# A change to a kernel

A Trainium2 kernel in Tile for eight cores. Each change is traced through the code before it is run; then its result is given, and at the end why.

## The inputs

From the reference program:

~~~python
D_MODEL = 1024
BATCH = 1
SEQ = 1024
DEPTH = 1
GDN_HEADS = 4
GDN_HEAD_DIM = 128
GDN_WIDTH = GDN_HEADS * GDN_HEAD_DIM
GDN_CONV = 4
GDN_CHUNK = 64
DIL_HEADS = 8
DIL_HEAD_DIM = 64
DIL_WIDTH = DIL_HEADS * DIL_HEAD_DIM
DIL_PATTERNS = ((128, 1), (512, 4), (2048, 16))
BAND_BLOCK = 128
MIX_WIDTH = GDN_WIDTH + DIL_WIDTH
IN_COLS = 3 * GDN_WIDTH + GDN_WIDTH + 2 * GDN_HEADS + 3 * DIL_WIDTH
D_FF = 2816
FFN_CONV = 3
EPS = 1e-6
kernel_name = "hymba_gdn_dilated_convffn"
_drawn_inputs = setup_float32
def setup_float32(seed: int = 0) -> dict:
    key = jax.random.key(0)
    ks = jax.random.split(key, 14)
    f32 = jnp.float32
    x = jax.random.normal(ks[0], (BATCH, SEQ, D_MODEL), f32)
    norm1_w = 1.0 + 0.02 * jax.random.normal(ks[1], (DEPTH, D_MODEL), f32)
    w_in = jax.random.normal(ks[2], (DEPTH, D_MODEL, IN_COLS), f32) * D_MODEL ** -0.5
    conv_qkv_w = jax.random.normal(ks[3], (DEPTH, GDN_CONV, 3 * GDN_WIDTH), f32) * GDN_CONV ** -0.5
    a_log = jnp.log(jax.random.uniform(ks[4], (DEPTH, GDN_HEADS), f32, 1.0, 16.0))
    dt = jnp.exp(jax.random.uniform(ks[5], (DEPTH, GDN_HEADS), f32, math.log(1e-3), math.log(1e-1)))
    dt_bias = dt + jnp.log(-jnp.expm1(-dt))
    gdn_norm_w = 1.0 + 0.02 * jax.random.normal(ks[6], (DEPTH, GDN_HEAD_DIM), f32)
    w_out = jax.random.normal(ks[7], (DEPTH, MIX_WIDTH, D_MODEL), f32) * MIX_WIDTH ** -0.5
    norm2_w = 1.0 + 0.02 * jax.random.normal(ks[8], (DEPTH, D_MODEL), f32)
    w_up = jax.random.normal(ks[9], (DEPTH, D_MODEL, 2 * D_FF), f32) * D_MODEL ** -0.5
    ffn_conv_w = jax.random.normal(ks[10], (DEPTH, FFN_CONV, 2 * D_FF), f32) * FFN_CONV ** -0.5
    w_down = jax.random.normal(ks[11], (DEPTH, D_FF, D_MODEL), f32) * D_FF ** -0.5
    final_norm_w = 1.0 + 0.02 * jax.random.normal(ks[12], (D_MODEL,), f32)
    return {"x": x, "norm1_w": norm1_w, "w_in": w_in, "conv_qkv_w": conv_qkv_w,
            "a_log": a_log, "dt_bias": dt_bias, "gdn_norm_w": gdn_norm_w, "w_out": w_out,
            "norm2_w": norm2_w, "w_up": w_up, "ffn_conv_w": ffn_conv_w, "w_down": w_down,
            "final_norm_w": final_norm_w}
def setup_float32(seed=0):
    import zlib
    import numpy as np
    out = dict(_drawn_inputs(seed))
    spreads = {}
    factors = {'norm1_w': 3.633, 'gdn_norm_w': 6.476, 'norm2_w': 12.03, 'final_norm_w': 8.342}
    for name, (base, spread) in spreads.items():
        noise = np.random.default_rng([zlib.crc32(name.encode()), seed]).standard_normal(out[name].shape)
        drawn = base * np.exp(spread * noise) if base else spread * noise
        out[name] = __import__('jax').numpy.asarray(drawn.astype(out[name].dtype))
    for name, factor in factors.items():
        out[name] = (out[name] * factor).astype(out[name].dtype)
    return out
def setup_inputs():
    return {k: jnp.asarray(v).astype(jnp.bfloat16) for k, v in setup_float32(0).items()}
~~~

## The kernel

This version passes the check below.

~~~python
import numpy as np
import ml_dtypes
from concourse import bass, mybir
from concourse.kernels.custom_comms.mesh import tile_mesh_allgather_device, tile_mesh_alltoall_device
BF = mybir.dt.bfloat16
F32 = mybir.dt.float32
ACT = mybir.ActivationFunctionType
OP = mybir.AluOpType
GROUPS = [list(range(8))]
NC1 = 5
def input_shard_spec():
    return {}
def _consts():
    p = np.arange(128)[:, None]
    f = np.arange(128)[None, :]
    ident = (p == f).astype(np.float32)
    ones = np.ones((128, 128), np.float32)
    levels = []
    for e in range(7):
        s = 1 << e
        levels.append(((p // (2 * s) == f // (2 * s)) & ((p // s) % 2 == 0) & ((f // s) % 2 == 1)).astype(np.float32))
    def strip_block(d, transposed):
        q, k = (f, p) if transposed else (p, f)
        dist = 128 * d + q - k
        c = (dist <= 128).astype(np.float32) + ((dist % 4 == 0) & (dist <= 512)) + (dist % 16 == 0)
        c = np.where(dist >= 0, c, 0)
        return np.where(c > 0, np.log(np.maximum(c, 1)), -1e30).astype(np.float32)
    s1 = np.concatenate([strip_block(d, False) for d in range(7, -1, -1)], 1)
    s2 = np.concatenate([strip_block(d, True) for d in range(8)], 1)
    small = np.concatenate([ident, ones, -ident], 1).astype(ml_dtypes.bfloat16)
    lev = np.concatenate(levels, 1).astype(ml_dtypes.bfloat16)
    strips = np.concatenate([s1, s2], 1).astype(ml_dtypes.bfloat16)
    tri = (f >= p).astype(np.float32)
    dec = np.where(f >= p, 0.0, -1e30).astype(np.float32)
    f32c = np.concatenate([tri, dec], 1).astype(np.float32)
    flags = np.zeros((8, 128, 4), np.float32)
    for c in range(8):
        flags[c, :, 0] = c % 2
        flags[c, :, 1] = 1 - c % 2
    return small, lev, strips, f32c, flags
def kernel(tc, ins, outs):
    nc = tc.nc
    V, A, G, T, SP = nc.vector, nc.scalar, nc.gpsimd, nc.tensor, nc.sync
    pid = nc.partition_id()
    h = pid // 2
    half = pid % 2
    c_small, c_lev, c_strips, c_f32, c_flags = _consts()
    d_small = nc.inline_tensor(c_small, name="c_small")
    d_lev = nc.inline_tensor(c_lev, name="c_lev")
    d_strips = nc.inline_tensor(c_strips, name="c_strips")
    d_f32 = nc.inline_tensor(c_f32, name="c_f32")
    d_flags = nc.inline_tensor(c_flags, name="c_flags")
    x = ins["x"][0]
    w_in = ins["w_in"][0].rearrange("(k p) f -> p k f", p=128)
    P = tc.alloc_tile_pool(name="persist", bufs=1, side="left")
    wo = P.tile([128, 8, 1024], BF, name="wo")
    wu1 = P.tile([128, 8, 2, NC1 * 256], BF, name="wu1")
    cs = P.tile([128, 384], BF, name="cs")
    ident, ones, nident = cs[:, 0:128], cs[:, 128:256], cs[:, 256:384]
    xres = P.tile([128, 8, 130], BF, name="xres")
    fw = P.tile([128, 1024], BF, name="fw")
    prm = P.tile([128, 32], F32, name="prm")
    fcw = P.tile([128, 3, 44], F32, name="fcw")
    eps = P.tile([128, 2], F32, name="eps")
    recv = P.tile([128, 8, 260], BF, name="recv")
    V.memset(eps[:, 0:1], 1e-6)
    V.memset(eps[:, 1:2], -0.5 * float(np.log(128.0)))
    Q = tc.alloc_tile_pool(name="ph1b", bufs=1, side="left")
    Z = tc.alloc_tile_pool(name="ph1a", bufs=1, side="right")
    PS = tc.alloc_tile_pool(name="ps", bufs=1, space=bass.MemoryType.PSUM)
    def bank(name, dt=F32, tag="b"):
        return PS.tile([128, 512 if dt == F32 else 1024], dt, name=name, tag=tag, bufs={"b": 6, "d": 2}[tag])
    def dbank(name, dt=F32):
        return bank(name, dt, "d")
    def after(a, b):
        dep = mybir.DependencyInfo(mybir.DependencyClass.NoSync, mybir.DependencyReason.SCHED_ONLY)
        tc.add_manual_dep(a.ins, b.ins.name, dep, reason="table order")
        return a
    xT = Z.tile([128, 8, 1040], BF, name="xT")
    W = Z.tile([128, 4, 8, 128], BF, name="W")
    Wd = Z.tile([128, 8, 3, 64], BF, name="Wd")
    Wba = Z.tile([128, 8, 8], BF, name="Wba")
    raw1 = Z.tile([16, 128], BF, name="raw1")
    raw2 = Z.tile([13, 128], BF, name="raw2")
    rawf = Z.tile([44, 3, 128], BF, name="rawf")
    flg = Q.tile([128, 4], F32, name="flg")
    lev = Q.tile([128, 7, 128], BF, name="lev")
    strips = Q.tile([128, 2, 1024], BF, name="strips")
    f32c = Q.tile([128, 2, 128], F32, name="f32c")
    tri, dec = f32c[:, 0, :], f32c[:, 1, :]
    ab = Z.tile([128, 2], BF, name="ab")
    onef = Z.tile([1, 4], F32, name="onef")
    for k in range(8):
        SP.dma_start(out=xT[:, k, 16:1040], in_=x[:, k * 128 : (k + 1) * 128], transpose=True)
    A.dma_start(out=raw1[0:8, :], in_=ins["norm1_w"][0].rearrange("(a b) -> a b", b=128))
    A.dma_start(out=cs[:], in_=d_small[:, :])
    for s in (1, 0):
        A.dma_start(out=W[:, s, :, :], in_=w_in[:, :, bass.ds(h * 128 + s * 512, 128)])
    nle = A.preload_act_table_set("natural_log_exp_and_others")
    G.dma_start(out=raw1[8:16, :], in_=ins["norm2_w"][0].rearrange("(a b) -> a b", b=128))
    G.dma_start(out=Wba[:], in_=w_in[:, :, 2048:2056])
    for s in range(3):
        G.dma_start(out=raw2[4 * s : 4 + 4 * s, :], in_=ins["conv_qkv_w"][0][:, bass.ds(h * 128 + s * 512, 128)])
    G.dma_start(out=raw2[12:13, :], in_=ins["gdn_norm_w"][:, :])
    G.dma_start(out=flg[:], in_=d_flags[bass.ds(pid, 1), :, :].rearrange("o p f -> (o p) f"))
    G.dma_start(out=ab[:, 0:1], in_=ins["a_log"][:, bass.ds(h, 1)].to_broadcast([128, 1]))
    G.dma_start(out=ab[:, 1:2], in_=ins["dt_bias"][:, bass.ds(h, 1)].to_broadcast([128, 1]))
    pay = Q.tile([128, 9, 260], BF, name="pay")
    G.memset(pay[:], 0.0)
    V.memset(xT[:, :, 0:16], 0.0)
    V.memset(onef[:], 1.0)
    for s in (2, 3):
        SP.dma_start(out=W[:, s, :, :], in_=w_in[:, :, bass.ds(h * 128 + s * 512, 128)])
    for s in range(3):
        SP.dma_start(out=Wd[:, :, s, :], in_=w_in[:, :, bass.ds(2056 + s * 512 + pid * 64, 64)])
    SP.dma_start(out=f32c[:], in_=d_f32[:, :].rearrange("p (a b) -> p a b", a=2))
    SP.dma_start(out=lev[:], in_=d_lev[:, :].rearrange("p (a b) -> p a b", a=7))
    SP.dma_start(out=strips[:], in_=d_strips[:, :].rearrange("p (a b) -> p a b", a=2))
    SP.dma_start(out=rawf[:], in_=ins["ffn_conv_w"][0].rearrange("t (f p) -> f t p", p=128))
    prev = []
    def bulk(out, in_):
        d = SP.dma_start(out=out, in_=in_)
        prev.append(d)
        if len(prev) > 2:
            dep = mybir.DependencyInfo(mybir.DependencyClass.Sync, mybir.DependencyReason.DATA)
            tc.add_manual_dep(d.ins, prev[-3].ins.name, dep, reason="two weight loads in flight")
    wo_src = ins["w_out"][0].rearrange("(k p) f -> p k f", p=128)
    for c in range(4):
        bulk(wo[:, 2 * c : 2 * c + 2, :], wo_src[:, 2 * c : 2 * c + 2, :])
    wu_src = ins["w_up"][0].rearrange("(k p) f -> p k f", p=128)
    for c in range(NC1):
        for o in range(2):
            bulk(wu1[:, :, o, c * 256 : (c + 1) * 256], wu_src[:, :, o * 2816 + c * 256 : o * 2816 + (c + 1) * 256])
    n1, n2 = prm[:, 0:8], prm[:, 8:16]
    wz = Z.tile([128, 512], BF, name="wz")
    V.memset(wz[:], 0.0)
    dm = dbank("dm")
    for i in range(34):
        T.matmul(dm[:, 0:256], wz[:, 0:128], wz[:, 0:256], start=True, stop=True)
    tp = dbank("tp_prm", BF)
    T.transpose(tp[:, 0:16], raw1[:, :], ident[0:16, 0:16])
    V.tensor_copy(prm[:, 0:16], tp[:, 0:16])
    dg = Z.tile([128, 12, 128], BF, name="dg")
    xg = Z.tile([128, 8, 512], BF, name="xg")
    xh = Z.tile([128, 8, 4], BF, name="xh")
    Ws = Z.tile([128, 8, 192], BF, name="Ws")
    pg = [bank(f"pg{i}") for i in range(4)]
    pba = bank("pba")
    SS = [None, None]
    sadds = {}
    pe = []
    oth = 1 - half
    for k in range(8):
        xgi = V.tensor_scalar(xg[:, k, :], xT[:, k, bass.ds(half * 512 + 16, 512)], n1[:, k : k + 1], None, OP.mult)
        if k >= 3:
            after(xgi, sadds[k - 2])
        for o in range(2):
            sq = Z.tile([128, 512], BF, name=f"sq{o}", bufs=4)
            A.activation(sq[:], xT[:, k, bass.ds((half if o == 0 else oth) * 512 + 16, 512)], ACT.Square)
            if k == 0:
                SS[o] = sq
            else:
                S2 = Z.tile([128, 512], BF, name=f"S{o}", bufs=2)
                sadds[k] = V.tensor_tensor(S2[:], SS[o][:], sq[:], OP.add)
                SS[o] = S2
        for i in (1, 0):
            pe.append(T.matmul(pg[i][:], W[:, i, k, :], xg[:, k, :], start=(k == 0), stop=(k == 7)))
        for n in range(4):
            pbi = T.matmul(
                pba[:, 8 * n : 8 * n + 8], xg[:, k, n * 128 : (n + 1) * 128], Wba[:, k, :],
                start=(k == 0 and n == 0), stop=(k == 7), skip_group_check=True,
            )
        if k == 3:
            tp2 = dbank("tp_prm2", BF)
            T.transpose(tp2[:, 0:13], raw2[:, :], ident[0:13, 0:13])
            after(V.tensor_copy(prm[:, 16:29], tp2[:, 0:13]), sadds[3])
            for i in (1, 0, 2):
                for t in range(4):
                    G.tensor_scalar(dg[:, 4 * i + t, :], ident, prm[:, 16 + 4 * i + t : 17 + 4 * i + t], None, OP.mult)
        pe.append(pbi)
    dv = [sadds[7]]
    dv.append(V.tensor_tensor(xh[:, :, 0:3], xT[:, :, 525:528], n1.unsqueeze(2).to_broadcast([128, 8, 3]), OP.mult))
    G.tensor_copy(xres[:], xT[:, :, bass.ds(pid * 128 + 14, 130)])
    psr = dbank("psr")
    for n in range(4):
        T.matmul(psr[:, n : n + 1], SS[0][:, n * 128 : (n + 1) * 128], ones[:, 0:1], start=True, stop=True)
    T.matmul(psr[:, 4:7], ones, SS[1][:, 509:512], start=True, stop=True)
    for n in range(4):
        T.matmul(psr[:, 7 + n : 8 + n], SS[1][:, n * 128 : (n + 1) * 128], ones[:, 0:1], start=True, stop=True)
    psg = dbank("psg")
    pe.append(T.matmul(psg[:], ones, SS[0][:], start=True, stop=True))
    lnr = Z.tile([128, 12], F32, name="lnr")
    rsr = Z.tile([128, 12], F32, name="rsr")
    A.activation(lnr[:, 0:11], psr[:, 0:11], ACT.Ln, bias=eps[:, 0:1], scale=1.0 / 1024)
    A.activation(rsr[:, 0:11], lnr[:, 0:11], ACT.Exp, scale=-0.5)
    rs_own, rs_h = rsr[:, 0:4], rsr[:, 4:7]
    lnt = Q.tile([128, 512], F32, name="lnt", tag="f", bufs=2)
    rs_g = Z.tile([128, 512], F32, name="rs_g")
    A.activation(lnt[:], psg[:], ACT.Ln, bias=eps[:, 0:1], scale=1.0 / 1024)
    A.activation(rs_g[:], lnt[:], ACT.Exp, scale=-0.5)
    rs_bc = Z.tile([128, 1024], F32, name="rs_bc")
    rs_row = Z.tile([128, 8], F32, name="rs_row")
    pso = dbank("pso")
    T.matmul(pso[:], ones, SS[1][:], start=True, stop=True)
    lno = Q.tile([128, 512], F32, name="lno", tag="f", bufs=2)
    sm = Q.tile([128, 80], F32, name="sm")
    abf, ea = sm[:, 0:2], sm[:, 2:3]
    u, ba = sm[:, 8:16], sm[:, 16:24]
    g, gcs, kes, ge, gam, sh = (sm[:, 24 + 4 * i : 28 + 4 * i] for i in range(6))
    V.tensor_copy(abf, ab[:])
    A.activation(ea, abf[:, 0:1], ACT.Exp)
    dv.append(V.tensor_copy(sm[:, 48:80], pba[:, 0:32]))
    for i in range(1, len(dv)):
        after(dv[i], dv[i - 1])
    bav = sm[:, 48:80].rearrange("p (n c) -> p n c", n=4)
    V.tensor_tensor(ba[:, 0:4], bav[:, :, bass.ds(h, 1)].rearrange("p n o -> p (n o)"), rs_own, OP.mult)
    V.tensor_tensor(ba[:, 4:8], bav[:, :, bass.ds(h + 4, 1)].rearrange("p n o -> p (n o)"), rs_own, OP.mult)
    V.tensor_scalar(ba[:, 4:8], ba[:, 4:8], abf[:, 1:2], None, OP.add)
    V.tensor_scalar(u[:, 0:4], ba[:, 0:4], -1.0, 80.0, OP.mult, OP.min)
    V.scalar_tensor_tensor(u[:, 4:8], ba[:, 4:8], -1.0, ba[:, 4:8], OP.mult, OP.min)
    A.activation(u, u, ACT.Exp)
    lnu = A.activation(u, u, ACT.Ln, bias=1.0)
    A.activation(lno[:], pso[:], ACT.Ln, bias=eps[:, 0:1], scale=1.0 / 1024)
    rso = A.activation(rs_bc[:, bass.ds(oth * 512, 512)], lno[:], ACT.Exp, scale=-0.5)
    silu_set = after(after(A.preload_act_table_set("silu_and_others"), lnu), rso)
    G.tensor_copy(rs_bc[:, bass.ds(half * 512, 512)], rs_g[:])
    G.tensor_copy(rs_row[:, bass.ds(half * 4, 4)], rs_own)
    G.tensor_copy(rs_row[:, bass.ds(oth * 4, 4)], rsr[:, 7:11])
    V.scalar_tensor_tensor(g, ba[:, 4:8], 0.0, u[:, 4:8], OP.max, OP.add)
    V.tensor_scalar(g, g, ea, -1.0, OP.mult, OP.mult)
    gw = Z.tile([128, 4, 128], F32, name="gw")
    cin = Z.tile([128, 3, 515], BF, name="cin")
    act3 = Q.tile([128, 3, 512], BF, name="act3")
    silus = []
    cins = {}
    pbh = bank("pbh")
    def project(i):
        for k in range(8):
            pe.append(T.matmul(pg[i][:], W[:, i, k, :], xg[:, k, :], start=(k == 0), stop=(k == 7)))
    def conv(i):
        for k in range(8):
            pe.append(T.matmul(pbh[:, 4 * i : 4 * i + 3], W[:, i, k, :], xh[:, k, 0:3], start=(k == 0), stop=(k == 7)))
        V.scalar_tensor_tensor(cin[:, i, 0:3], pbh[:, 4 * i : 4 * i + 3], flg[:, 0:1], rs_h, OP.mult, OP.mult)
        cins[i] = V.tensor_tensor(cin[:, i, 3:515], pg[i][:], rs_g[:], OP.mult)
        pc = bank("pc")
        for t in range(4):
            pe.append(T.matmul(pc[:], dg[:, 4 * i + t, :], cin[:, i, t : t + 512], start=(t == 0), stop=(t == 3)))
        silus.append(after(A.activation(act3[:, i, :], pc[:], ACT.Silu), silu_set))
    project(2)
    conv(1)
    project(3)
    zt = Z.tile([128, 512], BF, name="zt")
    szw = Q.tile([128, 512], BF, name="szw")
    conv(0)
    V.tensor_tensor(zt[:], pg[3][:], rs_g[:], OP.mult)
    silus.append(after(A.activation(szw[:], zt[:], ACT.Silu), silu_set))
    V.tensor_copy(gw[:], g.unsqueeze(2).to_broadcast([128, 4, 128]))
    conv(2)
    for i in range(1, len(pe)):
        after(pe[i], pe[i - 1])
    nle = A.preload_act_table_set("natural_log_exp_and_others")
    for q in silus:
        after(nle, q)
    pgc = bank("pgc")
    T.matmul(pgc[:, 0:4], tri, g, start=True, stop=True)
    pgb = bank("pgb")
    for n in range(4):
        T.matmul(pgb[:, n * 128 : (n + 1) * 128], gw[:, n, :], tri, start=True, stop=True)
    V.tensor_copy(gcs, pgc[:, 0:4])
    V.tensor_tensor(sh, gcs, u[:, 0:4], OP.add)
    kq = Q.tile([128, 4, 2, 128], BF, name="kq")
    for j, i in ((0, 1), (1, 0)):
        sqk = Q.tile([128, 512], BF, name="sqk", tag="h", bufs=4)
        sqi = V.tensor_tensor(sqk[:], act3[:, i, :], act3[:, i, :], OP.mult)
        pss = bank("pss")
        pssi = T.matmul(pss[:], ones, sqk[:], start=True, stop=True)
        l2 = Q.tile([128, 512], F32, name="l2", tag="f", bufs=2)
        after(A.activation(l2[:], pss[:], ACT.Ln, bias=eps[:, 0:1]), nle)
        r2 = Q.tile([128, 512], BF, name="r2", tag="h", bufs=4)
        if j == 0:
            A.activation(r2[:], l2[:], ACT.Exp, scale=-0.5)
        else:
            r2i = A.activation(r2[:], l2[:], ACT.Exp, scale=-0.5, bias=eps[:, 1:2])
        V.tensor_tensor(kq[:, :, j, :], act3[:, i, :].rearrange("p (n t) -> p n t", n=4), r2[:].rearrange("p (n t) -> p n t", n=4), OP.mult)
    for k in range(8):
        after(V.tensor_scalar(Ws[:, k, :], Wd[:, k, :, :].rearrange("p a b -> p (a b)"), n1[:, k : k + 1], None, OP.mult), cins[0])
    pd = [dbank(f"pd{i}") for i in range(2)]
    for i in (0,):
        for k in range(8):
            pdi = T.matmul(pd[i][:], Ws[:, k, 0:128], xT[:, k, 16 + i * 512 : 528 + i * 512], start=(k == 0), stop=(k == 7))
            if k == 0:
                after(pdi, pssi)
    E = Q.tile([128, 4, 128], F32, name="E")
    for n in range(4):
        es = V.scalar_tensor_tensor(E[:, n, :], pgb[:, n * 128 : (n + 1) * 128], sh[:, n : n + 1], dec, OP.subtract, OP.add)
        after(es, sqi)
    pgl = pgb[:].rearrange("p (n t) -> p n t", n=4)[:, :, 127]
    V.tensor_tensor(kes, pgl, sh, OP.subtract)
    after(A.activation(E[:], E[:], ACT.Exp), r2i)
    after(A.activation(kes, kes, ACT.Exp), r2i)
    after(A.activation(ge, pgl, ACT.Exp), r2i)
    after(A.activation(gam, gcs, ACT.Exp), r2i)
    gam_bc = Q.tile([128, 512], BF, name="gam_bc")
    after(A.activation(gam_bc[:], pgb[:], ACT.Exp), r2i)
    LT = Q.tile([128, 4, 2, 128], BF, name="LT")
    for m in range(2):
        pk = bank("pk")
        for i in range(2):
            n = 2 * m + i
            pk_last = T.matmul(pk[:, i * 256 : (i + 1) * 256], kq[:, n, 0, :], kq[:, n, :, :].rearrange("p a b -> p (a b)"), start=True, stop=True)
        V.tensor_tensor(
            LT[:, 2 * m : 2 * m + 2, :, :], pk[:].rearrange("p (n a b) -> p n a b", n=2, a=2),
            E[:, 2 * m : 2 * m + 2, :].unsqueeze(2).to_broadcast([128, 2, 2, 128]), OP.mult,
        )
    rhs = Q.tile([128, 4, 2, 128], BF, name="rhs")
    ke = Q.tile([128, 4, 128], BF, name="ke")
    ptk = bank("ptk", BF)
    ptv = bank("ptv", BF)
    for n in range(4):
        T.transpose(ptk[:, n * 128 : (n + 1) * 128], kq[:, n, 0, :], ident)
        T.transpose(ptv[:, n * 128 : (n + 1) * 128], act3[:, 2, n * 128 : (n + 1) * 128], ident)
    A.activation(rhs[:, :, 0, :], ptv[:, 0:512].rearrange("p (n d) -> p n d", n=4), ACT.Copy)
    for n in range(4):
        A.activation(rhs[:, n, 1, :], ptk[:, n * 128 : (n + 1) * 128], ACT.Copy, scale=gam[:, n : n + 1])
        V.tensor_scalar(ke[:, n, :], ptk[:, n * 128 : (n + 1) * 128], kes[:, n : n + 1], None, OP.mult)
    gI = Q.tile([128, 4, 128], F32, name="gI")
    for n in range(4):
        G.tensor_scalar(gI[:, n, :], ident, ge[:, n : n + 1], None, OP.mult)
    XX = [None, None]
    CT = []
    PX = []
    for s in range(7):
        CT.append(Q.tile([128, 4, 128], BF, name=f"ct{s}"))
    for m in range(2):
        V.tensor_tensor(CT[0][:, 2 * m : 2 * m + 2, :], LT[:, 2 * m : 2 * m + 2, 0, :], lev[:, 0, :].unsqueeze(1).to_broadcast([128, 2, 128]), OP.mult)
    for s in range(1, 7):
        (V if s < 3 else G).tensor_tensor(CT[s][:], LT[:, :, 0, :], lev[:, s, :].unsqueeze(1).to_broadcast([128, 4, 128]), OP.mult)
    def evac_x(m, s):
        xx = Q.tile([128, 2, 2, 128], BF, name=f"xx{s}_{m}", tag=f"xx{m}", bufs=2)
        if s < 6:
            A.activation(xx[:, 0, :, :], PX[m][0][:, 0:256].rearrange("p (a b) -> p a b", a=2), ACT.Copy)
        V.tensor_copy(xx[:, 1, :, :], PX[m][1][:, 0:256].rearrange("p (a b) -> p a b", a=2))
        XX[m] = xx
    for m in range(2):
        pxa, pxb = bank("px"), bank("px")
        PX.append((pxa, pxb))
        for i in range(2):
            sl = slice(i * 128, (i + 1) * 128)
            T.matmul(pxa[:, sl], ident, ident, start=(i == 0), stop=False, skip_group_check=True)
            T.matmul(pxb[:, sl], ident, ident, start=(i == 0), stop=False, skip_group_check=True)
        for i in range(2):
            n = 2 * m + i
            sl = slice(i * 128, (i + 1) * 128)
            T.matmul(pxa[:, sl], CT[0][:, n, :], nident, start=False, stop=True, skip_group_check=True)
        for i in range(2):
            n = 2 * m + i
            sl = slice(i * 128, (i + 1) * 128)
            px_last = T.matmul(pxb[:, sl], nident, CT[0][:, n, :], start=False, stop=True, skip_group_check=True)
        evac_x(m, 0)
    for i in (1,):
        for k in range(8):
            pdi = T.matmul(pd[i][:], Ws[:, k, 0:128], xT[:, k, 16 + i * 512 : 528 + i * 512], start=(k == 0), stop=(k == 7))
            if k == 0:
                after(pdi, pk_last)
    qa = Q.tile([65, 1024], BF, name="qa")
    ka = Q.tile([65, 1024], BF, name="ka")
    V.memset(ka[64:65, :], 1.0)
    for i in range(2):
        sl = slice(i * 512, (i + 1) * 512)
        V.scalar_tensor_tensor(qa[0:64, sl], pd[i][0:64, :], 0.125, rs_bc[0:64, sl], OP.mult, OP.mult)
        V.tensor_tensor(ka[0:64, sl], pd[i][64:128, :], rs_bc[64:128, sl], OP.mult)
    va = Q.tile([128, 8, 128], BF, name="va")
    V.memset(va[:, :, 64:128], 1.0)
    tpf = dbank("tp_fcw", BF)
    for t in range(3):
        T.transpose(tpf[:, t * 64 : t * 64 + 44], rawf[:, t, :], ident[0:44, 0:44])
    V.tensor_copy(fcw[:], tpf[:, 0:192].rearrange("p (t f) -> p t f", t=3)[:, :, 0:44])
    for s in range(1, 7):
        for m in range(2):
            xx = XX[m]
            pt = bank("pt")
            for i in range(2):
                pti = T.matmul(pt[:, i * 128 : (i + 1) * 128], CT[s][:, 2 * m + i, :], xx[:, 0, i, :], start=True, stop=True)
            ts = Q.tile([128, 2, 128], BF, name=f"ts{m}", bufs=2)
            ptv = pt[:, 0:256].rearrange("p (a b) -> p a b", a=2)
            A.activation(ts[:], ptv, ACT.Copy, scale=-1.0)
            for i in range(2):
                if s < 6:
                    T.matmul(PX[m][0][:, i * 128 : (i + 1) * 128], xx[:, 1, i, :], ts[:, i, :], start=False, stop=True, skip_group_check=True)
            for i in range(2):
                T.matmul(PX[m][1][:, i * 128 : (i + 1) * 128], ts[:, i, :], xx[:, 1, i, :], start=False, stop=True, skip_group_check=True)
            evac_x(m, s)
        if s in (1, 3):
            i0 = 4 * (s // 2)
            pvv = dbank("pvv")
            for i in range(i0, i0 + 4):
                for k in range(8):
                    pvi = T.matmul(pvv[:, (i - i0) * 64 : (i - i0 + 1) * 64], xT[:, k, 16 + i * 128 : 144 + i * 128], Ws[:, k, 128:192], start=(k == 0), stop=(k == 7))
                    if k == 0:
                        after(pvi, pti)
            V.tensor_tensor(
                va[:, i0 : i0 + 4, 0:64], pvv[:, 0:256].rearrange("p (i d) -> p i d", i=4),
                rs_row[:, i0 : i0 + 4].unsqueeze(2).to_broadcast([128, 4, 64]), OP.mult,
            )
    qd = Q.tile([128, 4, 128], BF, name="qd")
    V.tensor_tensor(qd[:], kq[:, :, 1, :], gam_bc[:].rearrange("p (n t) -> p n t", n=4), OP.mult)
    V.tensor_scalar(szw[:], szw[:], prm[:, 28:29], None, OP.mult)
    VW = Q.tile([128, 4, 2, 128], BF, name="VW")
    AT = Q.tile([128, 4, 128], BF, name="AT")
    QT = Q.tile([128, 4, 128], BF, name="QT")
    for m in range(2):
        pv = bank("pv")
        for i in range(2):
            n = 2 * m + i
            T.matmul(pv[:, i * 256 : (i + 1) * 256], XX[m][:, 1, i, :], rhs[:, n, :, :].rearrange("p a b -> p (a b)"), start=True, stop=True)
        if m == 0:
            A.activation(VW[:, 0:2, :, :].rearrange("p n a b -> p (n a b)"), pv[:], ACT.Copy)
        else:
            V.tensor_copy(VW[:, 2:4, :, :].rearrange("p n a b -> p (n a b)"), pv[:])
    for m in range(2):
        pa = bank("pa")
        for i in range(2):
            T.matmul(pa[:, i * 128 : (i + 1) * 128], VW[:, 2 * m + i, 1, :], ke[:, 2 * m + i, :], start=True, stop=True)
        V.tensor_tensor(AT[:, 2 * m : 2 * m + 2, :], gI[:, 2 * m : 2 * m + 2, :], pa[:, 0:256].rearrange("p (n t) -> p n t", n=2), OP.subtract)
    Sn, Ph = [], []
    for n in range(4):
        pst = bank("pst")
        T.matmul(pst[:, 0:128], ke[:, n, :], VW[:, n, 0, :], start=True, stop=(n == 0))
        if n > 0:
            T.matmul(pst[:, 0:128], AT[:, n, :], Sn[-1][:], start=False, stop=True)
        st = Q.tile([128, 128], BF, name=f"st{n}")
        A.activation(st[:], pst[:, 0:128], ACT.Copy)
        Sn.append(st)
    Sall = Q.tile([128, 8, 128], BF, name="Sall")
    tile_mesh_allgather_device(tc, Sall[:], Sn[3][:], "R p f -> S p R f", replica_groups=GROUPS)
    for n in range(3):
        pph = bank("pph")
        T.matmul(pph[:, 0:128], AT[:, n, :], ident if n == 0 else Ph[-1][:], start=True, stop=True)
        ph = Q.tile([128, 128], BF, name=f"ph{n}")
        V.tensor_copy(ph[:], pph[:, 0:128])
        Ph.append(ph)
    pq = bank("pq")
    for n in range(4):
        T.matmul(pq[:, n * 128 : (n + 1) * 128], VW[:, n, 1, :], LT[:, n, 1, :], start=True, stop=True)
    V.tensor_tensor(QT[:], qd[:], pq[:].rearrange("p (n t) -> p n t", n=4), OP.subtract)
    po = bank("po")
    for n in range(4):
        T.matmul(po[:, n * 128 : (n + 1) * 128], VW[:, n, 0, :], LT[:, n, 1, :], start=(n == 0), stop=False, skip_group_check=True)
    for n in range(1, 4):
        T.matmul(po[:, n * 128 : (n + 1) * 128], Sn[n - 1][:], QT[:, n, :], start=False, stop=False, skip_group_check=True)
    pqp = bank("pqp")
    QP = Q.tile([128, 4, 128], BF, name="QP")
    for n in range(1, 4):
        T.matmul(pqp[:, n * 128 : (n + 1) * 128], Ph[n - 1][:], QT[:, n, :], start=True, stop=True)
    V.tensor_copy(QP[:, 0, :], QT[:, 0, :])
    A.activation(QP[:, 1:4, :], pqp[:, 128:512].rearrange("p (n t) -> p n t", n=3), ACT.Copy)
    Sin = Q.tile([128, 128], BF, name="Sin")
    V.tensor_scalar(Sin[:], Sall[:, bass.ds(h * 2, 1), :].rearrange("p o f -> p (o f)"), flg[:, 0:1], None, OP.mult)
    T.matmul(po[:], Sin[:], QP[:].rearrange("p n t -> p (n t)"), start=False, stop=True, skip_group_check=True)
    osq = Q.tile([128, 512], BF, name="osq", tag="h", bufs=4)
    A.activation(osq[:], po[:], ACT.Square)
    o1 = Q.tile([128, 512], BF, name="o1", tag="h", bufs=4)
    V.tensor_tensor(o1[:], po[:], szw[:], OP.mult)
    pos = bank("pos")
    T.matmul(pos[:], ones, osq[:], start=True, stop=True)
    ol = Q.tile([128, 512], F32, name="ol", tag="f", bufs=2)
    orr = Q.tile([128, 512], BF, name="orr", tag="h", bufs=4)
    A.activation(ol[:], pos[:], ACT.Ln, bias=eps[:, 0:1], scale=1.0 / 128)
    A.activation(orr[:], ol[:], ACT.Exp, scale=-0.5)
    o1v = o1[:].rearrange("p (n t) -> p n t", n=4)
    orv = orr[:].rearrange("p (n t) -> p n t", n=4)
    V.tensor_tensor(pay[:, bass.ds(half * 4, 4), 2:130], o1v, orv, OP.mult)
    V.tensor_tensor(pay[:, bass.ds(half * 4 + 1, 4), 0:2], o1v[:, :, 126:128], orv[:, :, 126:128], OP.mult)
    Z.release()
    U = tc.alloc_tile_pool(name="wu2", bufs=1, side="right")
    wu2 = U.tile([128, 8, 2, 2816 - NC1 * 256], BF, name="wu2")
    for c in range(NC1, 11):
        for o in range(2):
            lo = (c - NC1) * 256
            bulk(wu2[:, :, o, lo : lo + 256], wu_src[:, :, o * 2816 + c * 256 : o * 2816 + (c + 1) * 256])
    wd1 = U.tile([128, 12, 1024], BF, name="wd1")
    wd_src = ins["w_down"][0].rearrange("(f p) c -> p f c", p=128)
    for c in range(6):
        bulk(wd1[:, 2 * c : 2 * c + 2, :], wd_src[:, 2 * c : 2 * c + 2, :])
    bulk(fw[:], ins["final_norm_w"][:].unsqueeze(0).to_broadcast([128, 1024]))
    def wup(k, o, f):
        if f < 2 * NC1:
            return wu1[:, k, o, f * 128 : (f + 1) * 128]
        return wu2[:, k, o, (f - 2 * NC1) * 128 : (f - 2 * NC1 + 1) * 128]
    mx = Q.tile([128, 8, 2], F32, name="mx")
    mb = Q.tile([128, 8], BF, name="mb")
    for i in range(8):
        L = (i + 1) * 128
        nb = 0
        for c0 in range(0, L, 512):
            w = min(512, L - c0)
            ps = dbank("s1")
            T.matmul(ps[:, 0:w], ident, strips[:, 0, 1024 - L + c0 : 1024 - L + c0 + w], start=True, stop=False)
            T.matmul(ps[:, 0:w], qa[0:64, i * 128 : (i + 1) * 128], ka[0:64, c0 : c0 + w], start=False, stop=True)
            V.reduce_max(mx[:, i, nb : nb + 1], ps[:, 0:w], axis=mybir.AxisListType.X)
            nb += 1
        if nb == 1:
            V.tensor_scalar(mb[:, i : i + 1], mx[:, i, 0:1], -1.0, None, OP.mult)
        else:
            V.scalar_tensor_tensor(mb[:, i : i + 1], mx[:, i, 0:1], mx[:, i, 1:2], mx[:, i, 0:1], OP.max, OP.max)
            V.tensor_scalar(mb[:, i : i + 1], mb[:, i : i + 1], -1.0, None, OP.mult)
        if i % 4 == 3:
            pm = dbank("pm")
            for j in range(4):
                T.matmul(pm[0:1, j * 128 : (j + 1) * 128], mb[:, i - 3 + j : i - 2 + j], ident, start=True, stop=True)
            A.activation(qa[64:65, (i - 3) * 128 : (i + 1) * 128], pm[0:1, :], ACT.Copy)
    for gq in range(2):
        pn = dbank("pn")
        nk = 4 * (gq + 1)
        for j in range(nk):
            q0 = max(j * 128, gq * 512)
            w = (gq + 1) * 512 - q0
            d0 = q0 - j * 128
            ps = bank("s2")
            T.matmul(ps[:, 0:w], ident, strips[:, 1, d0 : d0 + w], start=True, stop=False)
            T.matmul(ps[:, 0:w], ka[:, j * 128 : (j + 1) * 128], qa[:, q0 : q0 + w], start=False, stop=True)
            pT = Q.tile([128, 512], BF, name="pT", bufs=3)
            after(A.activation(pT[:, 0:w], ps[:, 0:w], ACT.Exp), nle)
            T.matmul(pn[:, 512 - w : 512], va[:, j, :], pT[:, 0:w], start=(j == 0), stop=(j == nk - 1), skip_group_check=True)
        rl = Q.tile([128, 512], F32, name="rl", tag="f", bufs=2)[0:64, :]
        rd = Q.tile([128, 512], F32, name="rd", tag="f", bufs=2)[0:64, :]
        A.activation(rl, pn[64:128, :], ACT.Ln)
        A.activation(rd, rl, ACT.Exp, scale=-1.0)
        pnv = pn[0:64, :].rearrange("p (n t) -> p n t", n=4)
        rdv = rd.rearrange("p (n t) -> p n t", n=4)
        V.tensor_tensor(pay[0:64, 4 * gq : 4 * gq + 4, 132:260], pnv, rdv, OP.mult)
        V.tensor_tensor(pay[0:64, 4 * gq + 1 : 4 * gq + 5, 130:132], pnv[:, :, 126:128], rdv[:, :, 126:128], OP.mult)
    dm2 = dbank("dm2")
    for i in range(14):
        T.matmul(dm2[:, 0:390], ident, pay[:, 0:3, 130:260], start=True, stop=True)
    tile_mesh_alltoall_device(tc, recv[:], pay[:, 0:8, :], replica_groups=GROUPS)
    PS.release()
    Q.release()
    Q = tc.alloc_tile_pool(name="ph2", bufs=1, side="left")
    PS = tc.alloc_tile_pool(name="ps2", bufs=6, space=bass.MemoryType.PSUM)
    PO = tc.alloc_tile_pool(name="ps3", bufs=1, space=bass.MemoryType.PSUM)
    def bank(name, dt=F32):
        return PS.tile([128, 512 if dt == F32 else 1024], dt, name=name, tag="b")
    wd2 = Q.tile([128, 10, 1024], BF, name="wd2")
    for c in range(5):
        bulk(wd2[:, 2 * c : 2 * c + 2, :], wd_src[:, 12 + 2 * c : 14 + 2 * c, :])
    mix = Q.tile([128, 4, 260], BF, name="mix")
    rv = recv[:].rearrange("p (a b) f -> p a b f", b=2)
    V.tensor_tensor(mix[:, :, 0:130], rv[:, :, 0, 0:130], rv[:, :, 1, 0:130], OP.add)
    A.activation(mix[0:64, :, 130:260], rv[0:64, :, 0, 130:260], ACT.Copy)
    V.tensor_copy(mix[64:128, :, 130:260], rv[0:64, :, 1, 130:260])
    x1 = Q.tile([128, 8, 130], F32, name="x1")
    x1b = Q.tile([128, 8, 128], BF, name="x1b")
    x1n = Q.tile([128, 8, 130], BF, name="x1n")
    sq2 = Q.tile([128, 8, 130], BF, name="sq2")
    h2 = Q.tile([128, 8, 130], BF, name="h2")
    pss = PO.tile([128, 512], F32, name="pss")
    for g0 in range(0, 8, 3):
        ng = min(3, 8 - g0)
        ps = bank("pw")
        for j in range(ng):
            m = g0 + j
            for c in range(8):
                r = mix[:, c, 0:130] if c < 4 else mix[:, c - 4, 130:260]
                T.matmul(ps[:, j * 130 : (j + 1) * 130], wo[:, c, m * 128 : (m + 1) * 128], r, start=(c == 0), stop=(c == 7))
        V.tensor_tensor(x1[:, g0 : g0 + ng, :], ps[:, 0 : ng * 130].rearrange("p (a b) -> p a b", a=ng), xres[:, g0 : g0 + ng, :], OP.add)
        A.activation(sq2[:, g0 : g0 + ng, :], x1[:, g0 : g0 + ng, :], ACT.Square)
        V.tensor_tensor(x1n[:, g0 : g0 + ng, :], x1[:, g0 : g0 + ng, :], n2[:, g0 : g0 + ng].unsqueeze(2).to_broadcast([128, ng, 130]), OP.mult)
        for j in range(ng):
            T.matmul(pss[:, 0:130], ones, sq2[:, g0 + j, :], start=(g0 + j == 0), stop=(g0 + j == 7))
    G.tensor_copy(x1b[:], x1[:, :, 2:130])
    l2 = Q.tile([128, 130], F32, name="l2")
    r2f = Q.tile([128, 130], F32, name="r2f")
    A.activation(l2[:], pss[:, 0:130], ACT.Ln, bias=eps[:, 0:1], scale=1.0 / 1024)
    r2e = A.activation(r2f[:], l2[:], ACT.Exp, scale=-0.5)
    silu2 = after(A.preload_act_table_set("silu_and_others"), r2e)
    V.tensor_tensor(h2[:], x1n[:], r2f[:].unsqueeze(1).to_broadcast([128, 8, 130]), OP.mult)
    po = [PO.tile([128, 512], F32, name="pss" if i == 0 else "po1") for i in range(2)]
    for i in range(2):
        for j in range(4):
            T.matmul(po[i][:, j * 128 : (j + 1) * 128], x1b[:, 4 * i + j, :], ident, start=(j == 0), stop=False, skip_group_check=True)
    at = Q.tile([128, 22, 128], BF, name="at")
    for g0 in range(0, 22, 3):
        ng = min(3, 22 - g0)
        res = []
        for half2 in range(2):
            ps = bank("pu")
            for j in range(ng):
                f = half2 * 22 + g0 + j
                for k in range(8):
                    T.matmul(ps[:, j * 130 : (j + 1) * 130], wup(k, half2, g0 + j), (x1n if g0 == 0 else h2)[:, k, :], start=(k == 0), stop=(k == 7))
            if g0 == 0:
                us = Q.tile([128, 3, 130], F32, name=f"us{half2}")
                V.tensor_tensor(us[:], ps[:, 0:390].rearrange("p (a b) -> p a b", a=3), r2f[:].unsqueeze(1).to_broadcast([128, 3, 130]), OP.mult)
                ps = us[:].rearrange("p a b -> p (a b)")
            cv = Q.tile([128, 3, 128], F32, name=f"cv{half2}", bufs=2)
            for j in range(ng):
                f = half2 * 22 + g0 + j
                b = j * 130
                A.activation(cv[:, j, :], ps[:, b + 2 : b + 130], ACT.Copy, scale=fcw[:, 2, f : f + 1])
                V.scalar_tensor_tensor(cv[:, j, :], ps[:, b + 1 : b + 129], fcw[:, 1, f : f + 1], cv[:, j, :], OP.mult, OP.add)
                V.scalar_tensor_tensor(cv[:, j, :], ps[:, b : b + 128], fcw[:, 0, f : f + 1], cv[:, j, :], OP.mult, OP.add)
            res.append(cv)
        sg = Q.tile([128, 3, 128], F32, name="sg", bufs=2)
        last_silu = after(A.activation(sg[:, 0:ng, :], res[0][:, 0:ng, :], ACT.Silu), silu2)
        (G if ng == 3 else V).tensor_tensor(at[:, g0 : g0 + ng, :], sg[:, 0:ng, :], res[1][:, 0:ng, :], OP.mult)
        for f in range(max(0, g0 - 3), 22 if ng < 3 else g0):
            for i in range(2):
                T.matmul(po[i][:], at[:, f, :], (wd1[:, f, i * 512 : (i + 1) * 512] if f < 12 else wd2[:, f - 12, i * 512 : (i + 1) * 512]), start=False, stop=(f == 21), skip_group_check=True)
    fss = Q.tile([128, 4], F32, name="fss")
    junk = Q.tile([128, 512], BF, name="junk", bufs=2)
    nle2 = after(A.preload_act_table_set("natural_log_exp_and_others"), last_silu)
    for i in range(2):
        junk = Q.tile([128, 512], BF, name="junk", bufs=2)
        A.activation(junk[:], po[i][:], ACT.Square, accum_out=fss[:, i : i + 1])
    V.tensor_tensor(fss[:, 2:3], fss[:, 0:1], fss[:, 1:2], OP.add)
    A.activation(fss[:, 3:4], fss[:, 2:3], ACT.Ln, bias=eps[:, 0:1], scale=1.0 / 1024)
    A.activation(fss[:, 3:4], fss[:, 3:4], ACT.Exp, scale=-0.5)
    fin = Q.tile([128, 1024], BF, name="fin")
    every = wo
    for i in range(2):
        V.scalar_tensor_tensor(fin[:, i * 512 : (i + 1) * 512], po[i][:], fss[:, 3:4], fw[:, i * 512 : (i + 1) * 512], OP.mult, OP.mult)
    tile_mesh_allgather_device(tc, every[:], fin[:], "R p f -> S p R f", replica_groups=GROUPS)
    SP.dma_start(out=outs[0][0].rearrange("(r p) f -> p r f", p=128), in_=every[:])
    PO.release()
    PS.release()
    Q.release()
    U.release()
    P.release()
~~~

## The check

Each version is built for the chip and then run in the instruction-level simulator with its race detector on. The run must end, and the outputs must be finite and agree with the reference within bounds. A version can fail by a data race, a semaphore race, a deadlock, NaN or inf, wrong values, a read of memory that it has not written, or a refusal by the build. The simulator fills memory that was never written with NaN and refuses most reads of bytes that still belong to an earlier tile. Tile gives a tile its slot at its first write; tiles of one tag take their slots in the order in which the code first writes them, while other ready work may be reordered; a deadlock over slots is found when the kernel is built.

## Change 1, to the kernel above

~~~diff
--- before.py
+++ after.py
@@ -455,13 +455,13 @@
     V.tensor_copy(QP[:, 0, :], QT[:, 0, :])
     A.activation(QP[:, 1:4, :], pqp[:, 128:512].rearrange("p (n t) -> p n t", n=3), ACT.Copy)
     Sin = Q.tile([128, 128], BF, name="Sin")
-    V.tensor_scalar(Sin[:], Sall[:, bass.ds(h * 2, 1), :].rearrange("p o f -> p (o f)"), flg[:, 0:1], None, OP.mult)
+    sin_i = V.tensor_scalar(Sin[:], Sall[:, bass.ds(h * 2, 1), :].rearrange("p o f -> p (o f)"), flg[:, 0:1], None, OP.mult)
     T.matmul(po[:], Sin[:], QP[:].rearrange("p n t -> p (n t)"), start=False, stop=True, skip_group_check=True)
     osq = Q.tile([128, 512], BF, name="osq", tag="h", bufs=4)
     A.activation(osq[:], po[:], ACT.Square)
     o1 = Q.tile([128, 512], BF, name="o1", tag="h", bufs=4)
     V.tensor_tensor(o1[:], po[:], szw[:], OP.mult)
-    pos = bank("pos")
+    pos = pq
     T.matmul(pos[:], ones, osq[:], start=True, stop=True)
     ol = Q.tile([128, 512], F32, name="ol", tag="f", bufs=2)
     orr = Q.tile([128, 512], BF, name="orr", tag="h", bufs=4)
@@ -480,8 +480,6 @@
             bulk(wu2[:, :, o, lo : lo + 256], wu_src[:, :, o * 2816 + c * 256 : o * 2816 + (c + 1) * 256])
     wd1 = U.tile([128, 12, 1024], BF, name="wd1")
     wd_src = ins["w_down"][0].rearrange("(f p) c -> p f c", p=128)
-    for c in range(6):
-        bulk(wd1[:, 2 * c : 2 * c + 2, :], wd_src[:, 2 * c : 2 * c + 2, :])
     bulk(fw[:], ins["final_norm_w"][:].unsqueeze(0).to_broadcast([128, 1024]))
     def wup(k, o, f):
         if f < 2 * NC1:
@@ -494,10 +492,14 @@
         nb = 0
         for c0 in range(0, L, 512):
             w = min(512, L - c0)
-            ps = dbank("s1")
+            ps = (dbank if i < 4 else bank)("s1")
             T.matmul(ps[:, 0:w], ident, strips[:, 0, 1024 - L + c0 : 1024 - L + c0 + w], start=True, stop=False)
             T.matmul(ps[:, 0:w], qa[0:64, i * 128 : (i + 1) * 128], ka[0:64, c0 : c0 + w], start=False, stop=True)
-            V.reduce_max(mx[:, i, nb : nb + 1], ps[:, 0:w], axis=mybir.AxisListType.X)
+            rmx = V.reduce_max(mx[:, i, nb : nb + 1], ps[:, 0:w], axis=mybir.AxisListType.X)
+            if i < 6:
+                after(sin_i, rmx)
+            else:
+                after(rmx, sin_i)
             nb += 1
         if nb == 1:
             V.tensor_scalar(mb[:, i : i + 1], mx[:, i, 0:1], -1.0, None, OP.mult)
@@ -542,13 +544,18 @@
     def bank(name, dt=F32):
         return PS.tile([128, 512 if dt == F32 else 1024], dt, name=name, tag="b")
     wd2 = Q.tile([128, 10, 1024], BF, name="wd2")
-    for c in range(5):
-        bulk(wd2[:, 2 * c : 2 * c + 2, :], wd_src[:, 12 + 2 * c : 14 + 2 * c, :])
     mix = Q.tile([128, 4, 260], BF, name="mix")
     rv = recv[:].rearrange("p (a b) f -> p a b f", b=2)
     V.tensor_tensor(mix[:, :, 0:130], rv[:, :, 0, 0:130], rv[:, :, 1, 0:130], OP.add)
     A.activation(mix[0:64, :, 130:260], rv[0:64, :, 0, 130:260], ACT.Copy)
-    V.tensor_copy(mix[64:128, :, 130:260], rv[0:64, :, 1, 130:260])
+    mixi = V.tensor_copy(mix[64:128, :, 130:260], rv[0:64, :, 1, 130:260])
+    sync = mybir.DependencyInfo(mybir.DependencyClass.Sync, mybir.DependencyReason.DATA)
+    for c in range(6):
+        bulk(wd1[:, 2 * c : 2 * c + 2, :], wd_src[:, 2 * c : 2 * c + 2, :])
+        if c == 0:
+            tc.add_manual_dep(prev[-1].ins, mixi.ins.name, sync, reason="loads after the exchange")
+    for c in range(5):
+        bulk(wd2[:, 2 * c : 2 * c + 2, :], wd_src[:, 12 + 2 * c : 14 + 2 * c, :])
     x1 = Q.tile([128, 8, 130], F32, name="x1")
     x1b = Q.tile([128, 8, 128], BF, name="x1b")
     x1n = Q.tile([128, 8, 130], BF, name="x1n")
@@ -574,7 +581,9 @@
     A.activation(l2[:], pss[:, 0:130], ACT.Ln, bias=eps[:, 0:1], scale=1.0 / 1024)
     r2e = A.activation(r2f[:], l2[:], ACT.Exp, scale=-0.5)
     silu2 = after(A.preload_act_table_set("silu_and_others"), r2e)
-    V.tensor_tensor(h2[:], x1n[:], r2f[:].unsqueeze(1).to_broadcast([128, 8, 130]), OP.mult)
+    r2 = Q.tile([128, 130], BF, name="r2")
+    V.tensor_copy(r2[:], r2f[:])
+    V.tensor_tensor(h2[:], x1n[:], r2[:].unsqueeze(1).to_broadcast([128, 8, 130]), OP.mult)
     po = [PO.tile([128, 512], F32, name="pss" if i == 0 else "po1") for i in range(2)]
     for i in range(2):
         for j in range(4):
@@ -603,23 +612,25 @@
             res.append(cv)
         sg = Q.tile([128, 3, 128], F32, name="sg", bufs=2)
         last_silu = after(A.activation(sg[:, 0:ng, :], res[0][:, 0:ng, :], ACT.Silu), silu2)
-        (G if ng == 3 else V).tensor_tensor(at[:, g0 : g0 + ng, :], sg[:, 0:ng, :], res[1][:, 0:ng, :], OP.mult)
-        for f in range(max(0, g0 - 3), 22 if ng < 3 else g0):
+        (G if g0 < 15 else V).tensor_tensor(at[:, g0 : g0 + ng, :], sg[:, 0:ng, :], res[1][:, 0:ng, :], OP.mult)
+        for f in range(max(0, g0 - 6), 22 if ng < 3 else max(0, g0 - 3)):
             for i in range(2):
                 T.matmul(po[i][:], at[:, f, :], (wd1[:, f, i * 512 : (i + 1) * 512] if f < 12 else wd2[:, f - 12, i * 512 : (i + 1) * 512]), start=False, stop=(f == 21), skip_group_check=True)
     fss = Q.tile([128, 4], F32, name="fss")
-    junk = Q.tile([128, 512], BF, name="junk", bufs=2)
     nle2 = after(A.preload_act_table_set("natural_log_exp_and_others"), last_silu)
+    fin = Q.tile([128, 1024], BF, name="fin")
+    fpre = Q.tile([128, 2, 512], F32, name="fpre")
     for i in range(2):
         junk = Q.tile([128, 512], BF, name="junk", bufs=2)
         A.activation(junk[:], po[i][:], ACT.Square, accum_out=fss[:, i : i + 1])
-    V.tensor_tensor(fss[:, 2:3], fss[:, 0:1], fss[:, 1:2], OP.add)
+    for i in (1, 0):
+        V.tensor_tensor(fpre[:, i, :], po[i][:], fw[:, i * 512 : (i + 1) * 512], OP.mult)
+    A.activation(fss[:, 2:3], fss[:, 0:1], ACT.Identity, bias=fss[:, 1:2])
     A.activation(fss[:, 3:4], fss[:, 2:3], ACT.Ln, bias=eps[:, 0:1], scale=1.0 / 1024)
     A.activation(fss[:, 3:4], fss[:, 3:4], ACT.Exp, scale=-0.5)
-    fin = Q.tile([128, 1024], BF, name="fin")
+    V.tensor_scalar(fin[:, 0:512], fpre[:, 0, :], fss[:, 3:4], None, OP.mult)
+    A.activation(fin[:, 512:1024], fpre[:, 1, :], ACT.Copy, scale=fss[:, 3:4])
     every = wo
-    for i in range(2):
-        V.scalar_tensor_tensor(fin[:, i * 512 : (i + 1) * 512], po[i][:], fss[:, 3:4], fw[:, i * 512 : (i + 1) * 512], OP.mult, OP.mult)
     tile_mesh_allgather_device(tc, every[:], fin[:], "R p f -> S p R f", replica_groups=GROUPS)
     SP.dma_start(out=outs[0][0].rearrange("(r p) f -> p r f", p=128), in_=every[:])
     PO.release()
~~~

### Trace

1. The diff, hunk by hunk.
 - `sin_i` names the `Sin` scaling. `pos = pq` replaces a fresh tag "b" bank (6 slots).
 - The six `wd1` loads leave the place after `wu2`.
 - `s1` banks stay in tag "d" (2 slots) for i < 4 and move to tag "b" for i >= 4. `rmx` gets edges to or from `sin_i`.
 - The `wd1` loads reappear after `mixi`, with a Sync edge on the first; the `wd2` loads follow them.
 - `r2` (bf16, 130 columns) is a copy of `r2f` and feeds `h2`.
 - The `at` product moves to V for g0 >= 15. The down matmuls lag by one more group.
 - The tail: an unused `junk` goes, `fpre` (f32, 2 x 512) is new, the sum becomes an ACT Identity, and `fin` is written half by V and half by A.

2. `pos = pq`. Does the matmul overwrite data still needed? `pq` is written by four matmuls and read once, in `V.tensor_tensor(QT[:], qd[:], pq[:]..., OP.subtract)`. `T.matmul(pos[:], ones, osq[:], start=True, stop=True)` needs `osq`, which needs `po` complete, which needs `QP`, which needs `QT`. The data chain alone puts the read first, and the tile history records the same write-after-read. Shape is 128 x 512 f32, one bank. With `start=True` the bank's bits are cleared and all 512 columns overwritten, as the Trainium skill's PSUM page states. `pq` now stays live until the `ol` Ln.

3. Direction of the new edges. `after(a, b)` makes a wait for b. For i = 0..5, `after(sin_i, rmx)` makes `Sin` wait for reductions traced later; for i = 6, 7, `after(rmx, sin_i)` makes those wait for `Sin`. Is there a cycle? `rmx` for i <= 5 reads `ps`, made from `ident`, `strips`, `qa[0:64]` and `ka`. `qa` and `ka` come from `pd`, `rs_bc` and `Ws`; none derives from `Sin`, `po` or `Sall`. The set before (i <= 5) and the set after (i >= 6) are disjoint, so the data graph has no loop. Both ends are Vector instructions, so NoSync is an order on one queue, carrying no data.

4. Slots of tag "d". First writes at this stage are `s1` i = 0, 1, 2, 3 (one each, since L <= 512), `pm`, then for i = 7 a second `pm`, then `pn`, `pn`, `dm2`. Each of the first four is freed by its own `rmx`; the first `pm` is freed by the ACT copy into `qa[64:65, 0:512]`. None of these waits on `Sin`. The second `pm` needs `mb` 4..7, hence `sin_i`, and nothing ahead of `sin_i` needs a later "d" tile. No circle here.

5. Slots of tag "b". Code order of first writes: ..., `pst` x4, `pph` x3, `pq`, `po`, `pqp`, then `s1` for i = 4, 5, 6, 7, two each (L = 640, 768, 896, 1024), then `s2`. The `pst` and `pph` banks are freed by copies that do not involve `Sin`; `pqp` is freed by the `QP` copy. `pq` and `po` remain held, which leaves 4 slots of 6. i = 4 takes two and frees them at its `rmx`; i = 5 likewise. That enables `sin_i`. i = 6, 7 may fill the 4 slots before `sin_i` and wait there. Does anything needed by `sin_i`, or by the release of `po` and `pq`, want a seventh bank? `T.matmul(po[:], Sin[:], ...)` uses `po`, and `pos` is `pq`. A separate `pos` would have come before `s1` in code order and waited for `Sin`, which waits for `s1` i = 5; the alias removes that circle. Then `rmx` 6 and 7 free their banks and `s2` proceeds.

6. Other tags touched by the delay. Tag "h" (4): `sqk`, `r2`, `sqk`, `r2`, `osq`, `o1`, `orr`; the earlier four end with `kq`. Tag "f" (2): `ol` precedes `rl` and `rd`, and `ol` waits only for `pos`; `rl` waits for `pn`, behind all of it. The order agrees. The name `bank` at this point is still the first definition, so `(dbank if i < 4 else bank)("s1")` resolves to tags "d" and "b".

7. Moved loads. Who first reads `wd1`? The down matmuls at g0 = 6, traced after the loads, so each read has its writer. In `bulk`, load c = 0 waits for the `fw` load's predecessor and, by the added line, for `mixi`. c = 1 has `prev[-3]` = the `fw` load, so it has no direct `mixi` edge; that is pacing only, since its destination region is already its own. c = 2 waits for c = 0. `mixi` depends on `recv`, not on any weight load, so there is no cycle. `wd1` sits in pool `U`, over released `Z` bytes, and its wait on `Z` readers is the same as for `wu2`.

8. `r2`. `V.tensor_copy(r2[:], r2f[:])` writes all 130 columns before `h2` reads them. Both `h2` inputs are SBUF from partition 0. Rounding a scale to bf16 costs at most about 2^-9 relative, similar to the rounding already in `x1n` and `h2`. The g0 = 0 branch still uses `r2f`, and the two scales agree to that rounding.

9. Down loop by hand. g0 = 0: range(0, 0). g0 = 3: range(0, 0). g0 = 6: 0..2. g0 = 12: 6..8. g0 = 18: 12..14. g0 = 21 (`ng` = 1): 15..21. All 22 indices occur once, each after its `at` write in code (f = 21 is written just above). `stop=(f == 21)` still falls on the last matmul into each of the two banks. `at` operands are all SBUF, legal on G and V.

10. Tail. `fss[:, 0:1]` and `fss[:, 1:2]` come from the Square `accum_out`; Identity with `bias=fss[:, 1:2]` yields their sum, as scale * in + bias. The ScalarE page says identity is in every table set, so no set is missing. Same-engine reads of a fresh accumulator need a wait by that page's sibling on VectorE; the tile history supplies a dependency here, since `fss` is a tracked tile.

11. `fpre` reads `po[i]` on V beside the ACT Square of the same bank. The PSUM page calls two readers on one bank a collision. The layer serializes two engines on a bank of one tensor, and the Squares are traced first, so each V read follows its Square. One PSUM input plus `fw` in SBUF is legal. `fpre` halves 1 and 0 are written before both scalings; `fin` columns 0:512 (V) and 512:1024 (A) cover 1024. Product po * fw * rs is unchanged.

12. Space in phase 2, per partition: P 67104, U 73728, Q with `fpre` 4096 and `r2` 288 about 62592; total 203424 against about 212,800 usable. It fits with about 9 KiB over for named tiles; what the exchange helpers allocate is not printed.

13. Weighing. The riskiest access is the forward edge `after(sin_i, rmx)` together with the tag "b" queue. `pos = pq` closes it, leaving four free banks for i = 4, 5 and a consistent order. The remaining doubt is the builder's treatment of an edge to a later-traced instruction, which the printed lines do not contradict. No fault found; a pass is forecast.

Verdict before the run: it passes the check (chance of passing: 84 in 100).

### Result

The version passed the check.

## Why change 1 passed

A near version deadlocked:

~~~text
concourse.bass_interp.DeadlockException: Deadlock detected!
Core 0, ins I-931, InstTensorScalarPtr from kernel.py::458 deadlocked waiting for instruction I-1005, InstTensorReduce from kernel.py::498 to start in instruction I-931
Core 0, ins I-931, InstTensorScalarPtr from kernel.py::458 deadlocked waiting for instruction I-1009, InstTensorReduce from kernel.py::498 to start in instruction I-931
Core 0, ins I-932, InstMatmult from kernel.py::459 deadlocked waiting for instruction I-931, InstTensorScalarPtr from kernel.py::458 to complete in instruction I-932
[cut]
~~~

From that version to this one:

~~~diff
--- before.py
+++ after.py
@@ -462,5 +462,5 @@
     o1 = Q.tile([128, 512], BF, name="o1", tag="h", bufs=4)
     V.tensor_tensor(o1[:], po[:], szw[:], OP.mult)
-    pos = bank("pos")
+    pos = pq
     T.matmul(pos[:], ones, osq[:], start=True, stop=True)
     ol = Q.tile([128, 512], F32, name="ol", tag="f", bufs=2)
~~~

The place most easily broken is the forward edge `after(sin_i, rmx)` for i < 6 combined with the slots of tag "b". `Sin` must wait for reductions traced after it, and for i = 4, 5 those reductions read banks from `(dbank if i < 4 else bank)("s1")`, that is, the same six slots as `po`, `pq` and `pos`.

In the near version `pos = bank("pos")` is a new tag "b" tile, first written before `s1` in code order. Its matmul needs `osq`, which needs `po` finished by the `Sin` matmul. Tiles of one tag take slots in that order, so `s1` of i = 4 and 5 stand behind `pos`, `pos` behind `Sin`, and `Sin` behind their `rmx`. The message shows this: the tensor-scalar I-931 waits for the reductions I-1005 and I-1009 to start, and the matmul I-932 waits for I-931. Those two are likely among the i = 4, 5 reductions; the cut message does not print their i.

`pos = pq` writes a bank already held, so the only first write of that tag between `po` and `s1` is that of `pqp`, which does not depend on `Sin`. The reuse is safe because `pq` is read only by the `QT` subtraction, which precedes `QP`, the `Sin` matmul and `osq`. `po` and `pq` hold two of six slots, leaving four for `s1`.

On a chip. No chip run of this version is shown, and a pass in the simulator leaves that open.

The trace in hindsight. The forecast was right, and step 5 decided it: it names the circle that a separate `pos` would make. Step 7's account of `prev[-3]` holds: it is the `fw` load's predecessor for c = 0 and the `fw` load for c = 1. Step 8 is false at "at most about 2^-9 relative": bf16 stores 7 fraction bits, so rounding to nearest can cost up to about 2^-8; its comparison with the rounding in `x1n` and `h2`, which are also bf16, still holds. Step 9's printed trips recount to 22 indices with 3..5 and 9..11 at g0 = 9 and 15. Step 10's "The ScalarE page says identity is in every table set" matches that page. Step 12's Q figure of "about 62592" has no printed sum. The doubt in step 13, an edge to a later-traced instruction, rested on unseen builder behaviour; the pass settles it for this case.

To carry over. When an instruction is made to wait for ones traced later, list every first write of the shared pool tag between the two, and check that none of them depends on the waiting instruction.
